# A change to a kernel

A Trainium2 kernel in Tile. Each change is traced through the code before it is run; then its result is given, and at the end why.

## The inputs

From the reference program:

~~~python
D_MODEL = 1024
BATCH = 1
SEQ = 512
DEPTH = 1
HEAD_DIM = 64
MEM_LEN = 256
GRID_W = 64
NA_HEADS = D_MODEL // (2 * HEAD_DIM)
NA_WIN_ROWS = 8
NA_WIN_COLS = 16
DIL_PAIRS = ((128, 1), (512, 4), (2048, 16))
DIL_GROUPS = len(DIL_PAIRS)
DIL_HEADS_PER_GROUP = D_MODEL // (4 * HEAD_DIM)
DIL_HEADS = DIL_GROUPS * DIL_HEADS_PER_GROUP
DIL_BLOCK = 128
MEM_HEADS = 4
T5_BUCKETS = 32
T5_MAX_DIST = 1024
N_GROUPS = 4
EXPERTS_PER_GROUP = 8
N_EXPERTS = N_GROUPS * EXPERTS_PER_GROUP
TOP_K = 2
D_EXPERT = D_MODEL // 2
MOE_BLOCK = 256
EPS = 1e-6
NEG_INF = -1e30
NA_W = NA_HEADS * HEAD_DIM
DIL_W = DIL_HEADS * HEAD_DIM
DIL_OUT_W = DIL_HEADS_PER_GROUP * HEAD_DIM
MEM_W = MEM_HEADS * HEAD_DIM
IN_COLS = 3 * NA_W + 3 * DIL_W + MEM_W
MIX_W = NA_W + DIL_OUT_W + MEM_W
IN_SPLITS = (NA_W, 2 * NA_W, 3 * NA_W, 3 * NA_W + DIL_W, 3 * NA_W + 2 * DIL_W, 3 * NA_W + 3 * DIL_W)
kernel_name = 'hybrid_natten_dilated_memory_hmoe_encoder'
_drawn_inputs = setup_inputs
def setup_inputs(seed: int = 0) -> dict:
    key = jax.random.key(seed)
    ks = jax.random.split(key, 18)
    f32 = jnp.float32
    def nrm(k, shape, sc):
        return jax.random.normal(k, shape, f32) * sc
    L = DEPTH
    return {
        'x': nrm(ks[0], (BATCH, SEQ, D_MODEL), 1.0),
        'mem': nrm(ks[1], (BATCH, MEM_LEN, D_MODEL), 1.0),
        'g_mix': 1.0 + nrm(ks[2], (L, D_MODEL), 0.02),
        'w_in': nrm(ks[3], (L, D_MODEL, IN_COLS), D_MODEL ** -0.5),
        'qk_gain': 1.0 + nrm(ks[4], (L, 3, 2, HEAD_DIM), 0.02),
        'na_rpb': nrm(ks[5], (L, NA_HEADS, 2 * NA_WIN_ROWS - 1, 2 * NA_WIN_COLS - 1), 0.1),
        't5_table': nrm(ks[6], (T5_BUCKETS, DIL_HEADS), 0.1),
        'g_mem': 1.0 + nrm(ks[7], (L, D_MODEL), 0.02),
        'w_mem_kv': nrm(ks[8], (L, D_MODEL, 2 * MEM_W), D_MODEL ** -0.5),
        'w_out': nrm(ks[9], (L, MIX_W, D_MODEL), MIX_W ** -0.5),
        'g_ffn': 1.0 + nrm(ks[10], (L, D_MODEL), 0.02),
        'w_r1': nrm(ks[11], (L, D_MODEL, N_GROUPS), D_MODEL ** -0.5),
        'b_r1': nrm(ks[12], (L, N_GROUPS), 0.01),
        'w_r2': nrm(ks[13], (L, D_MODEL, N_EXPERTS), D_MODEL ** -0.5),
        'b_r2': nrm(ks[14], (L, N_EXPERTS), 0.01),
        'w1': nrm(ks[15], (L, N_EXPERTS, D_MODEL, D_EXPERT), D_MODEL ** -0.5),
        'w3': nrm(ks[16], (L, N_EXPERTS, D_MODEL, D_EXPERT), D_MODEL ** -0.5),
        'w2': nrm(ks[17], (L, N_EXPERTS, D_EXPERT, D_MODEL), D_EXPERT ** -0.5),
    }
def setup_inputs(seed=0):
    import zlib
    import numpy as np
    out = dict(_drawn_inputs(seed))
    spreads = {}
    factors = {'g_mix': 3.76,
     'qk_gain': 4.464,
     'na_rpb': 2.933,
     't5_table': 3.163,
     'g_mem': 8.0,
     'b_r1': 23.648,
     'b_r2': 31.448,
     'g_ffn': 8.0}
    for name, (base, spread) in spreads.items():
        noise = np.random.default_rng([zlib.crc32(name.encode()), seed]).standard_normal(out[name].shape)
        drawn = base * np.exp(spread * noise) if base else spread * noise
        out[name] = jnp.asarray(drawn.astype(out[name].dtype))
    for name, factor in factors.items():
        out[name] = (out[name] * factor).astype(out[name].dtype)
    return out
~~~

## The kernel

This version passes the check below. Parts that the changes do not touch are left out, as marked.

~~~python
import math
from contextlib import ExitStack
import numpy as np
import concourse.bass as bass
import concourse.tile as tile
from concourse import mybir
from concourse.act_sets import SETS
from concourse.masks import make_identity
from concourse._compat import with_exitstack
F32 = mybir.dt.float32
F32R = mybir.dt.float32r
BF16 = mybir.dt.bfloat16
# ... lines 13 to 17 left out
PS = bass.MemoryType.PSUM
DR = bass.MemoryType.DRAM
P = 128
S = 512
D = 1024
KT = D // P
M = 256
NE = 32
NPAIR = 16
CAP = 64
FAR = 1024
# ... lines 29 to 35 stand in the diff
QA, KA, VA, QD, KD, VD, QM = 0, 512, 1024, 1536, 2304, 3072, 3840
@with_exitstack
def tile_encoder(ctx: ExitStack, tc, x, mem, g_mix, g_mem, g_ffk, w_in, w_kv, w_out, gains,
                 na_tab, dil_tab, w_r, b_r, w1, w3, w2, out):
    nc = tc.nc
    V = nc.vector
    cst = ctx.enter_context(tc.tile_pool(name="cst", bufs=1))
    drp = ctx.enter_context(tc.tile_pool(name="drp", bufs=1, space=DR))
    gov = drp.tile([S, NE], F32, name="gov")
    man = ExitStack()
    man.enter_context(tc.manual_schedule())
    def xtile(name, n=D):
# ... lines 48 to 54 stand in the diff
    gfk = cst.tile([P, 2, KT], F32, name="gfk")
    gn = cst.tile([P, 6], F32, name="gn")
    nc.scalar.add_instruction(mybir.InstLoadActFuncSet(
        name=nc.get_next_instruction_name(), engine=mybir.EngineType.Activation, ins=[], outs=[],
        act_func_set_id=LN_EXP))
    nc.scalar.dma_start(gx, g_mix)
    nc.scalar.dma_start(gn, gains)
    nc.scalar.dma_start(gm, g_mem)
    ident = cst.tile([P, P], F32, name="ident")
    make_identity(nc, ident)
    keep = ExitStack()
    r1 = keep.enter_context(tc.tile_pool(name="r1", bufs=1))
    def granule(kind, name, dt=F32):
        return big.tile([P, 4, 512], dt, name=name, tag=kind, bufs=BUFS[kind])
    att_stack = ExitStack()
    r3 = att_stack.enter_context(tc.tile_pool(name="r3", bufs=1, side="right"))
    for tag, n in (("kvm", 4), ("qTm", 4), ("dtmp", 2), ("vt", 2), ("vt", 2)):
        r3.tile([P, n * 256], F32, name="place", tag=tag, bufs=2 if tag == "vt" else 1)
    r2 = att_stack.enter_context(tc.tile_pool(name="r2", bufs=1, side="right"))
    wr = r2.tile([P, KT, 36], F32, name="wr")
    br = r2.tile([P, 36], F32, name="br")
# ... lines 76 to 80 left out
    pts, lgs = [0], set()
# ... lines 82 to 100 left out
    def advance(g):
        try:
            u = next(g)
            urgency[g] = 5 if u is None else u
        except StopIteration:
            active.remove(g)
    def phase():
        for g in sorted(active, key=lambda g: urgency.get(g, 5)):
            advance(g)
    def join(g):
        active.append(g)
# ... lines 112 to 124 left out
    def rstd_ops(st):
        return [
            ("V", 0.07, lambda: V.tensor_scalar(st[:, 1], st[:, 0], 1.0 / D, EPS, op0=ALU.mult, op1=ALU.add)),
            ("A", 0.1, lambda: nc.scalar.activation(st[:, 2], st[:, 1], AF.Ln)),
            ("A", 0.1, lambda: nc.scalar.activation(st[:, 2], st[:, 2], AF.Exp, scale=-0.5)),
            ("V", 0.07, lambda: V.tensor_mul(st[:, 3], st[:, 2], st[:, 2])),
            ("V", 0.07, lambda: V.tensor_mul(st[:, 3], st[:, 3], st[:, 1])),
            ("V", 0.07, lambda: V.tensor_scalar(st[:, 3], st[:, 3], -0.5, 1.5, op0=ALU.mult, op1=ALU.add)),
            ("V", 0.07, lambda: V.tensor_mul(st[:, 3], st[:, 3], st[:, 2])),
        ]
    def rstd_end(st):
# ... lines 136 to 163 stand in the diff
        def load(self, parts=1):
            self.raw = granule("g", "wc").rearrange("p a (b c) -> p (a b) c", c=2 * P)
            src = self.src[:, self.col:self.col + 2 * P].rearrange("(k p) c -> p k c", p=P)
# ... lines 167 to 205 stand in the diff
    def by_row(t):
        return t.rearrange("p (r c) -> p r c", r=8)
    def by_tok(t):
# ... lines 209 to 214 stand in the diff
        if not rot:
            return [(dst[:, n:n + P], src)]
        if a == 3:
            return [(dst[:, n + 64:n + P], src[:, 0:64]), (dst[:, 0:64], src[:, 64:P])]
        return [(dst[:, n + 64:n + P + 64], src)]
    def qk_post(g, a, p, gi, order, rot, fac, dst):
        r, rr = fac
        yield
        yield 0
        sq = r2.tile([P, 2 * P], F32, name="sq", tag="sq", bufs=1)
        raw = r2.tile([P, 4, 64], F32, name="raw", tag="raw", bufs=4)
        w = r2.tile([P, 3, 4], F32, name="rw", tag="rw", bufs=5)
        nc.scalar.activation(sq, p[:, 0:2 * P], AF.Square)
        nc.scalar.activation(raw.rearrange("p h d -> p (h d)"), p[:, 0:2 * P], AF.Copy)
        V.tensor_reduce(w[:, 0], sq.rearrange("p (h d) -> p h d", d=64), axis=AX.X, op=ALU.add)
        while not rows_ready:
            yield
        V.tensor_scalar(w[:, 0], w[:, 0], rr(a), EPS, op0=ALU.mult, op1=ALU.add)
        yield
        yield -3
        nc.scalar.activation(w[:, 1], w[:, 0], AF.Ln)
        nc.scalar.activation(w[:, 1], w[:, 1], AF.Exp, scale=-0.5)
        yield
        yield -1
        V.tensor_mul(w[:, 2], w[:, 1], w[:, 1])
        V.tensor_mul(w[:, 2], w[:, 2], w[:, 0])
        V.tensor_scalar(w[:, 2], w[:, 2], -0.5, 1.5, op0=ALU.mult, op1=ALU.add)
        V.scalar_tensor_tensor(w[:, 2], w[:, 2], r(a), w[:, 1], op0=ALU.mult, op1=ALU.mult)
        V.tensor_tensor(raw, raw, w[:, 2].unsqueeze(2).to_broadcast([P, 4, 64]), op=ALU.mult)
        yield 0
        yield from pt_wait()
        q = pt("qkT")
        for hp in range(2):
            nc.tensor.transpose(q[:, hp * P:(hp + 1) * P], raw[:, 2 * hp:2 * hp + 2].rearrange("p h d -> p (h d)"), ident)
        yield 2
        for hp in range(2):
            for d, s in places(dst[:, hp], q[:, hp * P:(hp + 1) * P], a, order, rot):
                nc.scalar.activation(d, s, AF.Copy, scale=gn[:, gi:gi + 1])
        g.left -= 1
# ... lines 254 to 258 left out
    def v_edge(g, p):
# ... lines 260 to 262 left out
        nc.scalar.activation(box_v["e"][0:64], p[0:64, 256:512].rearrange("p (h d) -> p h d", h=2), AF.Copy,
                             scale=fac[0:64, 2, 0, 0:1])
# ... lines 265 to 290 left out
    def softmax(lg, bias, lo, hi, pr, st, fill=True):
# ... lines 292 to 300 left out
        for j in range(2):
            src = pr[:, j, lo:hi] if bias is not None else lg[j][:, lo:hi]
            nc.scalar.activation(pr[:, j, lo:hi], src, AF.Exp, bias=st[:, j, 1:2], accum_out=st[:, j, 2:3])
    def chunks(hi):
        return [(c, min(P, hi - c)) for c in range(0, hi, P)]
    def transpose_p(pr, cs):
        q = pt("pT")
        for j in range(2):
            for n, (c, w) in enumerate(cs):
                o = (j * len(cs) + n) * P
                nc.tensor.transpose(q[:w, o:o + P], pr[:, j, c:c + w], ident)
        return q
    def evict_p(q, cs):
        m = len(cs)
        sv = r2.tile([P, 4, P], F32, name="pTs", tag="pT", bufs=2)[:, 0:2 * m].rearrange("p (j c) q -> p j c q", c=m)
        qv = q[:, 0:2 * m * P].rearrange("p (j c q) -> p j c q", j=2, c=m)
        if all(w == P for c, w in cs):
            V.tensor_copy(sv, qv)
        else:
            for n, (c, w) in enumerate(cs):
                V.tensor_copy(sv[:w, :, n], qv[:w, :, n])
        return sv
    def pv(acc, sv, v, cs):
        for n, (c, w) in enumerate(cs):
            for j in range(2):
                nc.tensor.matmul(acc[j * 64:(j + 1) * 64, :], v(n, j)[:w, :], sv[:w, j, n, :],
                                 start=(n == 0), stop=(n == len(cs) - 1), skip_group_check=True)
# ... lines 328 to 331 left out
        if g not in accs:
            accs[g] = bank("pv", 1, "acc")
        return accs[g]
    def ptile(name):
# ... lines 336 to 358 stand in the diff
        yield -2
        pr = ptile("pr")
        st = r2.tile([P, 2, 4], F32, name="st", tag="st", bufs=6)
        softmax(lg, bias, lo, hi, pr, st)
# ... lines 363 to 367 left out
        for j in range(2):
            V.tensor_scalar_mul(pr[:, j, lo:hi], pr[:, j, lo:hi], st[:, j, 3:4])
# ... lines 370 to 373 left out
        q = transpose_p(pr, chunks(hi))
        live[0] -= 1
        yield 0
        sv = evict_p(q, chunks(hi))
        yield 3
        acc = acc_of(g)
        place = slice(place * P, (place + 1) * P)
        pv(acc[:, place], sv, v, chunks(hi))
        yield
        after(acc, place)
        if last:
            turn[0] += 1
    dt = granule("b", "dt")
    qTd, kTd = {}, {}
    dil = {}
    def dil_unit(hp, g, i, left):
        yield from lg_wait(0, 1)
        if g == 0:
            lo, hi = (64, 256) if i == 0 else (0, 192) if i == 3 else (0, 256)
            ks = [(384, 128, 0), (0, 64, 128)] if i == 3 else [(128 * i + lo, hi - lo, lo)]
            lg = logits(qTd[0][:, hp], kTd[0][:, hp], i * P, ks)
# ... lines 395 to 484 left out
    def dil_pv(hp, g, i, box, turn_of, vready):
# ... lines 486 to 488 left out
        if g == 0:
            pr, lo, hi = dil[hp, 0, i]
# ... lines 491 to 499 left out
        if g == 0:
            cs = [(64, 64), (P, P)] if i == 0 else chunks(hi)
            q = transpose_p(pr, cs)
        else:
            q = pt("pT")
            for n in range(4):
                nc.tensor.transpose(q[:, n * P:(n + 1) * P], pr[:, n // 2, n % 2], ident)
# ... lines 507 to 515 left out
        else:
            for w in range(2):
                for j in range(2):
                    o = 256 * (w + 1) + (h0 + j) * 64
                    nc.tensor.matmul(acc[j * 64:(j + 1) * 64, i * P:(i + 1) * P], box_v["d"][:, i, o:o + 64], sv[:, w, j],
                                     start=(w == 0), stop=(w == 1), skip_group_check=True)
        yield
        if i == 3 and g == 1:
            tmp = r3.tile([P, 512], F32, name="dtmp", tag="dtmp", bufs=1)
            nc.scalar.activation(by_tok(tmp).rearrange("p s j -> p j s"), acc.rearrange("p (j s) -> p j s", j=4), AF.Copy)
            dil[hp, "tmp"] = tmp
            turn[0] += 1
        if i == 3 and g == 0:
            tmp = dil[hp, "tmp"]
            V.tensor_add(tmp, tmp, acc)
            turn[0] += 1
            yield
            yield
# ... lines 534 to 543 stand in the diff
        return [lambda a, i=i: fac[:, kind, i, a:a + 1] for i in range(2)]
    def qk(base, gi, order, rot, dd, key):
        def post(g, a, p):
            if key not in dd:
                dd[key] = qk_tile("qk")
# ... lines 549 to 556 stand in the diff
            mm["kv"] = r3.tile([P, 2, 2, M], F32, name="kvm", tag="kvm")
        return qk_post(g, a, p, 5, "nat", False, facs(4), mm["kv"][:, 0])
    def mem_v(g, a, p):
        return v_post(g, a, p, facs(4)[0], mm["kv"][:, 1, a])
    def mem_q(g, a, p):
        if "q" not in mm:
            mm["q"] = r3.tile([P, 2, S], F32, name="qTm", tag="qTm")
        return qk_post(g, a, p, 4, "col", False, facs(0), mm["q"])
    def dil_v(w):
        def post(g, a, p):
            if "d" not in box_v:
                t = xtile("vd")
                box_v["d"], box_v["row"], box_v["e"] = t[:, :, 0:768], t[:, :, 768:768 + P], t[:, 0:2, 768 + P:D]
            if w == 0 and a == 0:
                return v_edge(g, p)
            return v_post(g, a, p, facs(1 if w else 2)[0], box_v["d"][:, a, 256 * w:256 * (w + 1)])
        return Group(w_in, VD + 256 * w, post, "cls" if w else "rot")
    def na_v(n):
        def post(g, b, p):
# ... lines 576 to 578 left out
        return Group(w_in, VA + 256 * n, post, dims=True)
    qTd, kTd, qTa, kTa = {}, {}, {}, {}
    gq = [qk(QD, 2, "cls" if w else "nat", False, qTd, w) for w in range(3)]
    gk = [qk(KD, 3, "cls" if w else "nat", w == 0, kTd, w) for w in range(3)]
    km, vm = Group(w_kv, 0, mem_k, steps=2, rows=mT), Group(w_kv, M, mem_v, steps=2, rows=mT)
    qm = Group(w_in, QM, mem_q)
# ... lines 585 to 588 left out
    groups = [gq[0], gk[0], km, vm, qm, gq[1], gk[1], gq[2], gk[2], gv[0], gv[1], gv[2],
              aq[0], ak[0], av[0], aq[1], ak[1], av[1]]
    def room():
        return live[0] < NPR
    left = {0: [8], 1: [8]}
# ... lines 594 to 609 left out
    for hp in range(2):
        dil_logits(hp, 1)
        out_q.append((lambda hp=hp: left[hp][0] == 0, dil_merge(hp, boxes[hp])))
        for g in (1, 0):
            for i in range(4):
                out_q.append((lambda hp=hp: bool(boxes[hp]),
                              dil_pv(hp, g, i, boxes[hp], (T12 if g else T0)[hp], lambda: all(g.done for g in gv))))
    nab = {}
    na_order = [(hp, a) for hp in range(2) for a in range(4)] + [(hp, a) for a in range(4) for hp in (2, 3)]
    def na_prefetch(n):
        if n < len(na_order) and n not in nab:
            hp, a = na_order[n]
            lo, hi = NA_KEYS[a]
# ... lines 623 to 625 left out
            nc.scalar.dma_start(nab[n][:, :, 0:hi - lo],
                                na_tab[2 * hp:2 * hp + 2, :, NA_COL[a]:NA_COL[a] + hi - lo].rearrange("h p c -> p h c"))
    def na_unit(n, hp, a):
        lo, hi = NA_KEYS[a]
        ks = [(384, 128, 0), (0, 64, 128)] if a == 3 else [(128 * a + lo, hi - lo, lo)]
        def after(acc, place):
            mix_store(hp, acc[:, place], a)
            if hp == 3:
                done_last.append(a)
        yield from unit(TA[hp], a if hp < 2 else a % 2 * 2 + hp - 2, a, qTa[hp // 2][:, hp % 2], kTa[hp // 2][:, hp % 2], ks,
                        lambda j: nab[n][:, j], lo, hi,
                        lambda c, j: box_v["a"][:, (a + c) % 4, (2 * hp + j) * 64:(2 * hp + j + 1) * 64], lambda: av[hp // 2].done,
                        after, a == 3 and hp != 2, lambda: na_prefetch(n + 2))
    for n, (hp, a) in enumerate(na_order):
        soft_q.append((lambda hp=hp: ak[hp // 2].done and room(), na_unit(n, hp, a)))
    st = r2.tile([P, 4, 4], F32, name="rst", tag="rst", bufs=2)
    def rows_turn(a):
        q = [bank(f"lg{j}", 1, "rT") if a % 2 else pt("rT") for j in range(2)]
# ... lines 644 to 664 stand in the diff
            V.tensor_tensor_reduce(junk, x_sb[:, a], x_sb[:, a], 1.0, 0.0, ALU.mult, ALU.add, st[:, 0, a:a + 1])
        else:
            nc.scalar.activation(junk, x_sb[:, a], AF.Square, accum_out=st[:, 0, a:a + 1])
    rdr = drp.tile([S], F32, name="rdr")
    def fac_now():
        V.tensor_copy(fac[:, 0, 0], rstd_end(st))
        factor(0)
        rows_ready.append(True)
    def rows_late():
        yield
        q = rows_turn(2)
# ... lines 676 to 687 stand in the diff
        nc.scalar.dma_start(rdr.rearrange("(a p) -> p a", p=P), fac[:, 0, 0])
        for _ in range(4):
            yield
        nc.sync.dma_start(fac[:, 1, 0], rdr.rearrange("(s j) -> s j", j=4))
        nc.sync.dma_start(fac[:, 2, 0, 1:4], rdr[64:448].rearrange("(b p) -> p b", p=P))
        nc.sync.dma_start(fac[0:64, 2, 0, 0:1], rdr[448:512].rearrange("(p o) -> p o", o=1))
        for n, i, c, w in ((0, 0, 56, 8), (64, 0, 0, 8), (0, 1, 8, 16), (0, 2, 24, 16), (0, 3, 40, 16)):
            nc.sync.dma_start(fac[n:n + 8 * w, 3, 0, i:i + 1],
                                bass.AP(tensor=rdr.tensor, offset=rdr.offset + c, ap=[[1, w], [64, 8], [1, 1]]))
# ... lines 697 to 699 left out
    def factor(n):
        V.scalar_tensor_tensor(fac[:, n, 1], fac[:, n, 0], 1.0 / 64, fac[:, n, 0], op0=ALU.mult, op1=ALU.mult)
    mem_sb = granule("m", "mem_sb")
    ms = [[mem_sb[:, 2 * a + f] for f in range(2)] for a in range(2)]
    def mem_rows():
# ... lines 705 to 708 left out
        sm = r2.tile([P, 4, 4], F32, name="rst", tag="rst", bufs=2)
        for a in range(2):
            for f in range(2):
                junk = r2.tile([P, 512], BF16, name="junk", tag="pT", bufs=2)
                nc.scalar.activation(junk, ms[a][f], AF.Square, accum_out=sm[:, 0, 2 * f + a:2 * f + a + 1])
        for k in range(0, KT, 2):
# ... lines 715 to 717 left out
            for j in range(2):
                for a in range(2):
                    nc.tensor.transpose(q[:, (2 * j + a) * P:(2 * j + a + 1) * P],
                                        ms[a][(k + j) // 4][:, (k + j) % 4 * P:((k + j) % 4 + 1) * P], ident)
# ... lines 722 to 729 stand in the diff
                V.scalar_tensor_tensor(fac[:, 4, 1, 0:2], fac[:, 4, 0, 0:2], 1.0 / 64, fac[:, 4, 0, 0:2], op0=ALU.mult, op1=ALU.mult)
    def consts_late():
        yield
        nc.scalar.dma_start(wr, w_r.rearrange("(k p) c -> p k c", p=P))
        nc.scalar.dma_start(br, bass.AP(tensor=b_r.tensor, offset=b_r.offset, ap=[[0, P], [1, 36]]))
# ... lines 735 to 739 left out
        V.tensor_tensor(wr, wr, gfk[:, 1].unsqueeze(2).to_broadcast([P, KT, 36]), op=ALU.mult)
    def load_x(*rows, n=1):
        for a in rows:
# ... lines 743 to 750 stand in the diff
    groups[1].load()
    for a in range(2):
        for f in range(2):
# ... lines 754 to 774 stand in the diff
        wo_raw[n, hk] = t
    turns = [(pr, w) for pr in range(NPAIR) for w in range(3)]
    turns[-4], turns[-3] = turns[-3], turns[-4]
    order = [(pr, w, q, h) for pr, w in turns for q in range(2) for h in range(2)]
    order[2:6] = order[4:6] + order[2:4]
    wt, rings, loaded = {}, {}, [0]
    def w2_rows(e):
        return w2[e].rearrange("(p k) c -> p k c", k=4)
    def load_w(count=1):
        for _ in range(count):
            n = loaded[0]
            if n >= len(order):
                return
            loaded[0] += 1
            pr, w, q, h = order[n]
            e = pr + 16 * h
            kind = RING[n % len(RING)]
            if kind in BUFS:
                t = granule(kind, f"w{w}_{e}_{q}")
            else:
                t = rings[kind].tile([P, 4, 512], F32, name=f"w{w}_{e}_{q}", tag="ring" + kind, bufs=RING.count(kind))
            wt[pr, w, q, h] = t
            if w == 1 and pr == NPAIR - 1 and q == 1:
                for k in (0, 2) if h else ():
                    for i in range(2):
                        nc.sync.dma_start(wt[pr, w, q, i][:, k:k + 2], w3[pr + 16 * i].rearrange("(p k) c -> p k c", k=KT)[:, 4 + k:6 + k, :])
            elif w < 2:
                nc.sync.dma_start(t, (w1, w3)[w][e].rearrange("(p k) c -> p k c", k=KT)[:, 4 * q:4 * q + 4, :])
            elif n < len(order) - 2:
                nc.sync.dma_start(t, w2_rows(e)[:, :, q * 512:(q + 1) * 512])
            elif n == len(order) - 1:
# ... lines 806 to 820 stand in the diff
                post = g.products(a)
# ... lines 822 to 843 stand in the diff
        n = 0
        while not ready():
            step()
# ... lines 847 to 852 left out
    def small(name, shape, dt=F32):
        return rk.tile(shape, dt, name=name)
# ... lines 855 to 862 left out
    lg = r2.tile([P, 4, 36], F32, name="lgt")
# ... lines 864 to 871 left out
    nc.gpsimd.iota(iota, pattern=[[1, P]], base=1, channel_multiplier=0, allow_small_or_imprecise_dtypes=True)
    nc.gpsimd.iota(places_, pattern=[[FAR, 2], [1, CAP]], base=1, channel_multiplier=0, allow_small_or_imprecise_dtypes=True)
    nc.gpsimd.iota(eid, pattern=[[1, NE]], base=0, channel_multiplier=0, allow_small_or_imprecise_dtypes=True)
    nc.gpsimd.memset(half[:, 0:16], 0.0)
    nc.gpsimd.memset(half[:, 16:32], FAR / P)
    nc.gpsimd.iota(pos1, pattern=[[P, 4]], base=1, channel_multiplier=1, allow_small_or_imprecise_dtypes=True)
    nc.gpsimd.iota(down, pattern=[[-1, 4]], base=4, channel_multiplier=0, allow_small_or_imprecise_dtypes=True)
# ... lines 879 to 883 left out
    th, tl, Gs, first_x = [None] * 4, [None] * 4, [], []
# ... lines 885 to 895 left out
    def run_tasks():
        LAT = {"P": 0.15, "V": 0.13, "A": 0.2, "G": 0.15}
# ... lines 898 to 901 left out
        free, end, order, left = dict.fromkeys(LAT, 0.0), {}, [], list(tasks)
        for t in tasks:
            way(t)
        while left:
            best = None
            for t in left:
                if all(d in end for d in t.deps):
                    at = max([free[t.eng]] + [end[d] + (0 if d.eng == t.eng == "P" else LAT[d.eng] if d.eng == t.eng else 0.2) for d in t.deps])
                    key = (at, -t.way - LEAD * (3 - t.block))
# ... lines 911 to 922 left out
    LEAD = 1.0
    def route():
# ... lines 925 to 932 left out
        def rows(a):
# ... lines 934 to 939 left out
            def copy(n):
                if "tT" not in st:
                    st["tT"] = r3.tile([P, 2, 512], F32, name="tT", tag=("qTm", "kvm")[a % 2])
# ... lines 943 to 958 left out
            w = [task("V", 0.07, lambda: V.tensor_add(s[:, 0], sqs[:, a, 0:1], sqs[:, a, 1:2]), sq_done.get((a, 0)), sq_done.get((a, 1)))]
# ... lines 960 to 962 left out
            lgt = task("V", 0.17, lambda: V.scalar_tensor_tensor(lg[:, a], st["l"][:, 0:36], r, br, op0=ALU.mult, op1=ALU.add), rl, r_done)
            def high():
                if a < 3:
                    th[a], tl[a] = [qk_tile("th", F32R).rearrange("p a b -> p (a b)") for _ in range(2)]
# ... lines 967 to 983 left out
        def choose(a, lgt):
# ... lines 985 to 1021 left out
            for j in range(2):
                def slots(j=j):
# ... lines 1024 to 1034 left out
            E, eng, slow = (V, "V", 1) if a in ON_DVE else (nc.gpsimd, "G", 2)
# ... lines 1036 to 1069 left out
        for a, n in LISTED:
# ... lines 1071 to 1077 left out
            wop_prev.append(x_done[a, n])
            sq_done[a, n] = task("A", 0.62, lambda a=a, n=n: square(a, n), x_done[a, n])
        G_last = []
        for a in range(4):
            block[0] = a
            rows(a)
        task("P", 3.0, lambda: None, x_got[3, 1])
        run_tasks()
    ON_DVE = (3,)
# ... lines 1087 to 1094 left out
        if last:
            junk = r3.tile([P, 512], BF16, name="junk", tag="dtmp", bufs=1)
            nc.scalar.activation(junk, sl, AF.Square, accum_out=sqs[:, a, n:n + 1])
    pos = {}
# ... lines 1099 to 1125 stand in the diff
        def products():
            wo_products(a, n, (0, 1, 2, 3))
            join(wo_post(a, n, pos[n], True))
        until(lambda: a in done_last)
        step(products)
# ... lines 1131 to 1144 stand in the diff
    for tag, n, bufs in (("xT", 2, 6), ("u", 2, 1), ("uT", 2, 1), ("ringw", 8, 1), ("ringv", 8, 1)):
        for _ in range(bufs):
            wk_.tile([P, n * 256], F32, name="place", tag=tag, bufs=bufs)
    def scale_x(q, k0):
        xT = wk_.tile([P, 2, 2 * P], F32, name="xT", tag="xT", bufs=6)
        V.tensor_tensor(xT, q, gfk[:, 0, k0:k0 + 2].unsqueeze(2).to_broadcast([P, 2, 2 * P]), op=ALU.mult)
        return xT
    xT = [scale_x(q.rearrange("p (k s) -> p k s", k=2), 2 * i) for i, q in enumerate(first_x)]
    for a in range(4):
        V.tensor_scalar(slot[:, a], tb[0][:, 0:16], float(a * P), None, op0=ALU.subtract)
# ... lines 1155 to 1160 left out
    def one_hot(pr):
        ot = wk_.tile([P, 4, P], F32R, name="ot", tag="ot", bufs=2)
        V.tensor_tensor(ot, iota.unsqueeze(1).to_broadcast([P, 4, P]), slot[:, :, pr:pr + 1].to_broadcast([P, 4, P]), op=ALU.is_equal)
        return ot
    def spread(pr):
        G = G_tile()
        V.tensor_tensor(G, places_.unsqueeze(1).unsqueeze(1).to_broadcast([P, 4, 2, P]),
                        at[:, :, pr:pr + 2].unsqueeze(3).to_broadcast([P, 4, 2, P]), op=ALU.is_equal)
        return G
    def gather(G, k0):
        q = trp("xTp")
        for k in (k0, k0 + 1):
            for n, (t, a) in enumerate((t, a) for a in range(4) for t in (th, tl)):
# ... lines 1174 to 1178 left out
    def up_half(pr, w, q, p, between=()):
# ... lines 1180 to 1188 left out
    def up(pr, w, between=()):
# ... lines 1190 to 1217 left out
    G = Gs[0]
# ... lines 1219 to 1221 left out
    def gate_half(pr):
# ... lines 1223 to 1235 left out
        if pr % 2 == 0 and pr + 2 < NPAIR:
            G = spread(pr + 2)
        return u
    def hidden(pr, u):
# ... lines 1240 to 1253 left out
        uT = wk_.tile([P, 4, P], F32, name="uT", tag="uT", bufs=1)
# ... lines 1255 to 1281 left out
    def last_out(pr, uT):
# ... lines 1283 to 1310 left out
        while between:
            between.pop(0)()
# ... lines 1313 to 1326 left out
    for pr in range(NPAIR - 1):
        uT = hidden(pr, gate_half(pr))
        if pr == NPAIR - 2:
            u = gate_half(NPAIR - 1)
        expert_out(pr, uT)
# ... lines 1332 to 1336 left out
    man.close()
    moe.close()
    flag = nc.values_load(ovi[0:1, 0:1], min_val=0, max_val=2 * S)
    with tc.If(flag > 0):
# ... lines 1341 to 1351 stand in the diff
                    t = ov.tile([P, D], F32, name="ovt")
                    V.tensor_add(t, th[a], tl[a])
                    o = ov.tile([P, D], F32, name="ovo")
                    nc.sync.dma_start(o, x_rows(out, a))
                    tT = ov.tile([P, KT, P], F32, name="ovtT")
                    for k in range(KT):
                        q = ovs.tile([P, P], F32, name="ovq1")
                        nc.tensor.transpose(q, t[:, k * P:(k + 1) * P], ident)
                        V.tensor_scalar_mul(tT[:, k], q, gfk[:, 0, k:k + 1])
                    hp = []
# ... lines 1362 to 1368 stand in the diff
                    V.tensor_mul(u, u, hp[1])
                    uT = ov.tile([P, 4, P], F32, name="ovuT")
                    for f in range(4):
                        q = ovs.tile([P, P], F32, name="ovq1")
                        nc.tensor.transpose(q, u[:, f * P:(f + 1) * P], ident)
                        V.tensor_copy(uT[:, f], q)
# ... lines 1375 to 1381 stand in the diff
def _tables(na_rpb, t5_table):
    neg = np.float32(NEG)
    q = np.arange(P)
    cl, r = q // 8, q % 8
    rp = np.concatenate([na_rpb.reshape(8, 15 * 31), np.full((8, 1), neg, np.float32)], axis=1)
    parts = []
    for a, kc0, nk in ((0, 0, 23), (1, 8, 31), (3, 40, 24)):
# ... lines 1389 to 1394 left out
        parts.append(np.where(ok, ix, 465))
# ... lines 1396 to 1408 left out
    dil = np.concatenate([np.moveaxis(tp[i][:, :, 4 * g:4 * g + 4], 2, 0) for g, i in enumerate((i0, i1, i2))], axis=2)
# ... lines 1410 to 1424 left out
def kernel(**inputs):
# ... lines 1426 to 1431 left out
    for name, v in lay.items():
        arrays[f"in_{name}_dram"] = v
        args.append(nc.dram_tensor(f"in_{name}_dram", v.shape, mybir.dt.from_np(v.dtype), kind="ExternalInput").ap())
    args.append(nc.dram_tensor("out_0_dram", (S, D), F32, kind="ExternalOutput").ap())
# ... lines 1436 to 1439 left out
~~~

## The check

Each version is built for the chip and then run in the instruction-level simulator with its race detector on. The run must end, and the outputs must be finite and agree with the reference within bounds. A version can fail by a data race, a semaphore race, a deadlock, NaN or inf, wrong values, a read of memory that it has not written, or a refusal by the build. The simulator fills memory that was never written with NaN and refuses most reads of bytes that still belong to an earlier tile. Tile gives a tile its slot at its first write; tiles of one tag take their slots in the order in which the code first writes them, while other ready work may be reordered; a deadlock over slots is found when the kernel is built.

## Change 1, to the kernel above

~~~diff
--- before.py
+++ after.py
@@ -29,7 +29,7 @@
 F = 512
 EPS = 1e-6
 NEG = -1e30
-RING = "b q h h g g m m h h d e j k v w".split()
+RING = "f f f f b h h m g g g m d e v w".split()
 LN_EXP = [s.name for s in SETS].index("natural_log_exp_and_others")
 NA_KEYS = ((64, 248), (0, 248), (0, 248), (0, 192))
 NA_COL = (0, 184, 184, 432)
@@ -48,7 +48,7 @@
         return cst.tile([P, 4, n], F32, name=name, tag="x", padded_shape=[P, 4, D])
     rk = ctx.enter_context(tc.tile_pool(name="rk", bufs=1))
     big = ctx.enter_context(tc.tile_pool(name="big", bufs=1))
-    BUFS = {"q": 1, "g": 2, "h": 4, "b": 1, "m": 2}
+    BUFS = {"f": 4, "g": 3, "h": 2, "b": 1, "m": 2}
     x_sb = xtile("x_sb")
     gx = cst.tile([P, KT], F32, name="gx")
     gm = cst.tile([P, KT], F32, name="gm")
@@ -136,28 +136,14 @@
         for _, _, op in rstd_ops(st):
             op()
         return st[:, 3]
-    NW, NG = 7, 18
-    first_w = granule("q", "wq", F32R)
-    for tag in [f"mix{a}{c}" for a in range(3) for c in "hl"] + [f"w{i}" for i in range(4, 2 * NW)] + ["mix3h", "mix3l"]:
-        r1.tile([P, 512], F32R, name="place", tag=tag)
-    slots = [2 * NW - (8 * NG + 16) % (2 * NW)]
-    def pieces(n):
-        def piece():
-            i = slots[0] % (2 * NW)
-            slots[0] += 1
-            t = first_w[:, i] if i < 4 else r1.tile([P, 512], F32R, name="wp", tag=f"w{i}")
-            return t.rearrange("p (a b) -> p a b", b=n)
-        return [piece(), piece()]
-    def halves(src, dst, eng=None):
-        nc.scalar.activation(dst[0], src, AF.Copy)
-        (eng or nc.gpsimd).tensor_sub(dst[1], src, dst[0])
-        return dst
+    NG = 18
+    for tag in [f"mix{a}{c}" for a in range(4) for c in "hl"]:
+        r1.tile([P, 512], F32, name="place", tag=tag)
     amid, rows_ready = {}, []
     class Group:
         def __init__(self, src, col, post, order="nat", steps=4, rows=None, dims=False):
             self.src, self.col, self.post, self.order, self.steps, self.dims = src, col, post, order, steps, dims
             self.left, self.rows = steps, hT if rows is None else rows
-            self.hi, self.lo = [], []
         @property
         def done(self):
             return self.left == 0
@@ -167,39 +153,32 @@
             for i in range(0, KT, KT // parts):
                 ks = slice(i, i + KT // parts)
                 nc.sync.dma_start(self.raw[:, ks], src[:, ks])
-        def split(self, q, eng=None):
-            s = self.raw[:, 2 * q:2 * q + 2]
-            h, l = halves(s, pieces(2 * P), eng)
-            for k in range(2):
-                self.hi.append(h[:, k])
-                self.lo.append(l[:, k])
         def tokens(self, a):
             if self.order == "cls":
-                return [slice(a, S, 4)]
+                return [(h, 0, slice(a + 256 * h, min(a + 256 * (h + 1), S), 4)) for h in range(2)]
             if self.order == "rot":
-                return [slice(a * P - 64, a * P + 64)] if a else [slice(0, 64), slice(S - 64, S)]
-            return [slice(a * P, (a + 1) * P)]
+                if a == 0:
+                    return [(0, 0, slice(0, 64)), (0, 1, slice(S - 64, S))]
+                return [(h, 0, slice(a * P + 64 * h - 64, a * P + 64 * h)) for h in range(2)]
+            return [(h, 0, slice(a * P + 64 * h, a * P + 64 * h + 64)) for h in range(2)]
         def products(self, a):
             if not self.dims:
                 p = bank("pj", 2, "pj")
-                for n, tok in enumerate(self.tokens(a)):
+                toks = self.tokens(a)
+                for part in ([toks[:1], toks[1:]] if toks[1][1] else [toks]):
                     for k in range(KT):
                         amid.pop((a, k), lambda: None)()
-                        th, tl = self.rows["h"][k][:, tok], self.rows["l"][k][:, tok]
-                        o = p[0:th.shape[1], n * 2 * P:(n + 1) * 2 * P]
-                        nc.tensor.matmul(o, th, self.hi[k], start=(k == 0), stop=False)
-                        nc.tensor.matmul(o, th, self.lo[k], start=False, stop=False)
-                        nc.tensor.matmul(o, tl, self.hi[k], start=False, stop=(k == KT - 1))
+                        for h, n, tok in part:
+                            nc.tensor.matmul(p[h * 64:(h + 1) * 64, n * 2 * P:(n + 1) * 2 * P], self.rows[k][:, tok], self.raw[:, k],
+                                             start=(k == 0), stop=(k == KT - 1), skip_group_check=True)
                 return self.post(self, a, p)
             b, half = a // 2, a % 2
             if half == 0:
                 self.p = bank("pj", 2, "pj")
             for k in range(4 * half, 4 * half + 4):
-                h, l = self.hi[k][:, b * P:(b + 1) * P], self.lo[k][:, b * P:(b + 1) * P]
-                th, tl = self.rows["h"][k], self.rows["l"][k]
-                nc.tensor.matmul(self.p, h, th, start=(k == 0), stop=False)
-                nc.tensor.matmul(self.p, h, tl, start=False, stop=False)
-                nc.tensor.matmul(self.p, l, th, start=False, stop=(k == KT - 1))
+                for h in range(2):
+                    nc.tensor.matmul(self.p[h * 64:(h + 1) * 64, :], self.raw[:, k, b * P + h * 64:b * P + (h + 1) * 64], self.rows[k],
+                                     start=(k == 0), stop=(k == KT - 1), skip_group_check=True)
             return self.post(self, b, self.p) if half else None
     def by_col(t):
         return t.rearrange("p (c r) -> p r c", r=8)
@@ -209,6 +188,8 @@
         return t.rearrange("p (s j) -> p s j", j=4)
     def places(dst, src, a, order, rot):
         n = a * P
+        if order == "cls":
+            return [(dst.rearrange("p (j s) -> p s j", j=4)[:, 32 * a:32 * a + 32], by_tok(src))]
         if order == "col":
             d, s = by_col(dst)[:, 2 * a:2 * a + 2], src.rearrange("p (r c) -> p r c", r=2)
             return [(d[:, :, 8:64], s[:, :, 0:56]), (d[:, :, 0:8], s[:, :, 56:64])] if rot else [(d, s)]
@@ -336,23 +317,21 @@
         live[0] += 1
         return r2.tile([P, 2, 256], F32, name=name, tag="pr", bufs=NPR)
     NPR = 4
-    mixh, mixl, mixb = [None] * 8, [None] * 8, {}
-    done_last = []
-    def mix_tiles(k):
-        t = granule("m", "mixm", F32R)
-        for i in range(2):
-            mixh[k // 2 * 2 + i], mixl[k // 2 * 2 + i] = t[:, 2 * i], t[:, 2 * i + 1]
+    mixm, mixb = [None] * 8, {}
+    done_last, mix_done = [], set()
     def mix_store(k, src, a=None):
         if k < 4:
             if a not in mixb:
-                mixb[a] = [r1.tile([P, 4, P], F32R, name="mixb", tag=f"mix{a}{c}") for c in "hl"]
-            h, l = [t[:, k] for t in mixb[a]]
+                mixb[a] = r1.tile([P, 4, P], F32, name="mixb", tag=f"mix{a}h")
+            d = mixb[a][:, k]
         else:
-            if mixh[k] is None:
-                mix_tiles(k)
-            h, l = (mixh[k], mixl[k]) if len(src.shape) == 2 else (by_col(mixh[k]), by_col(mixl[k]))
-        nc.scalar.activation(h, src, AF.Copy)
-        V.tensor_sub(l, src, h)
+            if mixm[k] is None:
+                t = granule("m", "mixm")
+                for i in range(4):
+                    mixm[4 + i] = t[:, i]
+            mix_done.add(k)
+            d = mixm[k] if len(src.shape) == 2 else by_col(mixm[k])
+        nc.scalar.activation(d, src, AF.Copy)
     def unit(g, place, a, qT, kT, ks, bias, lo, hi, v, vready, after, last, then=None):
         yield from lg_wait(0, 1)
         lg = logits(qT, kT, a * P, ks)
@@ -534,10 +513,10 @@
             mix_store(4 + hp, by_row(tmp))
     def qk_tile(name, dt=F32):
         return big.tile([P, 2, S], dt, name=name, tag="qk", bufs=6)
-    hTg = {c: [granule("h", f"hT{c}{j}", F32R) for j in range(2)] for c in "hl"}
-    hT = {c: [g[:, k, :] for g in hTg[c] for k in range(4)] for c in "hl"}
-    mT2 = {c: [r1.tile([P, 2, M], F32R, name=f"mT{c}{q}", tag=f"mix{q}{c}") for q in range(4)] for c in "hl"}
-    mT = {c: [mT2[c][k // 2][:, k % 2, :] for k in range(KT)] for c in "hl"}
+    hTg = [granule("h", f"hT{j}") for j in range(2)]
+    hT = [g[:, k, :] for g in hTg for k in range(4)]
+    mT2 = [r1.tile([P, 2, M], F32, name=f"mT{q}", tag=f"mix{q}h") for q in range(4)]
+    mT = [mT2[k // 2][:, k % 2, :] for k in range(KT)]
     fac = cst.tile([P, 5, 2, 4], F32, name="fac")
     box_v = {}
     def facs(kind):
@@ -549,8 +528,8 @@
                 if base == QA:
                     na_prefetch(0)
                     na_prefetch(1)
-            return qk_post(g, a, p, gi, order, rot, facs(order == "cls"), dd[key])
-        return Group(w_in, base + key * 256, post, order)
+            return qk_post(g, a, p, gi, order, rot, facs(0), dd[key])
+        return Group(w_in, base + key * 256, post)
     mm = {}
     def mem_k(g, a, p):
         if "kv" not in mm:
@@ -644,21 +623,10 @@
         for k in range(KT):
             nc.tensor.transpose(q[k // 4][:, k % 4 * P:(k % 4 + 1) * P], x_sb[:, a, k * P:(k + 1) * P], ident)
         return q
-    def rows_split(a, q, *others):
-        others = list(others) + [lambda: None] * 4
-        ts = []
+    def rows_scale(a, q):
         for j in range(2):
-            t = r2.tile([P, 2, 256], F32, name="rt", tag="pr", bufs=NPR).rearrange("p a (b c) -> p (a b) c", c=P)
-            V.tensor_tensor(t, q[j].rearrange("p (b c) -> p b c", c=P), gx[:, 4 * j:4 * j + 4].unsqueeze(2).to_broadcast([P, 4, P]),
-                            op=ALU.mult)
-            ts.append(t)
-        hl = [[hTg[p][j][:, :, a * P:(a + 1) * P] for p in "hl"] for j in range(2)]
-        for j in range(2):
-            nc.scalar.activation(hl[j][0], ts[j], AF.Copy)
-            others[j]()
-        for j in range(2):
-            (nc.gpsimd if a else V).tensor_sub(hl[j][1], ts[j], hl[j][0])
-            others[2 + j]()
+            V.tensor_tensor(hTg[j][:, :, a * P:(a + 1) * P], q[j].rearrange("p (b c) -> p b c", c=P),
+                            gx[:, 4 * j:4 * j + 4].unsqueeze(2).to_broadcast([P, 4, P]), op=ALU.mult)
     def rows_squares(a):
         junk = r2.tile([P, D], BF16, name="junk", tag="pT", bufs=2)
         if a >= 2:
@@ -676,12 +644,12 @@
         yield
         rows_squares(2)
         rows_squares(3)
-        rows_split(2, q)
+        rows_scale(2, q)
         yield
         yield from lg_wait(0, 1)
         q = rows_turn(3)
         yield -1
-        rows_split(3, q)
+        rows_scale(3, q)
         fac_now()
         yield
         yield
@@ -722,8 +690,7 @@
             yield
             for j in range(2):
                 s = q[:, j * M:(j + 1) * M]
-                nc.scalar.activation(mT["h"][k + j], s, AF.Copy, scale=gm[:, k + j:k + j + 1])
-                V.scalar_tensor_tensor(mT["l"][k + j], s, gm[:, k + j:k + j + 1], mT["h"][k + j], op0=ALU.mult, op1=ALU.subtract)
+                nc.scalar.activation(mT[k + j], s, AF.Copy, scale=gm[:, k + j:k + j + 1])
             if k == 2:
                 V.tensor_add(sm[:, 0, 0:2], sm[:, 0, 0:2], sm[:, 0, 2:4])
                 V.tensor_copy(fac[:, 4, 0, 0:2], rstd_end(sm[:, :, 0:2]))
@@ -743,8 +710,8 @@
             for c in range(0, D, D // n):
                 nc.sync.dma_start(x_sb[:, a, c:c + D // n], x[a * P:(a + 1) * P, c:c + D // n])
     q = pt("warm")
-    for k in range(14):
-        nc.tensor.transpose(q[:, k % 4 * P:(k % 4 + 1) * P], ident, ident)
+    for k in range(10):
+        nc.tensor.matmul(q[:, k % 4 * P:(k % 4 + 1) * P], ident, ident, start=True, stop=True)
     load_x(0, n=2)
     groups[0].load(4)
     load_x(1, 2, 3)
@@ -754,21 +721,17 @@
             nc.sync.dma_start(ms[a][f], mem[a * P:(a + 1) * P, f * 512:(f + 1) * 512])
     for h in range(4):
         nc.sync.dma_start(dt[:, h], dil_tab[h])
-    q = rows_turn(0)
-    groups[0].split(0)
-    def split_rest():
-        groups[0].split(2, V)
-        groups[0].split(3)
-    rows_split(0, q, lambda: groups[0].split(1), *([lambda: None] * 2), split_rest)
+    groups[2].load()
+    rows_scale(0, rows_turn(0))
     def rows_next():
-        rows_split(1, rows_turn(1))
+        rows_scale(1, rows_turn(1))
         for g in range(3):
             V.tensor_scalar_mul(gn[:, 2 * g:2 * g + 1], gn[:, 2 * g:2 * g + 1], 0.125)
     for a in range(2):
         rows_squares(a)
     amid[0, 2] = rows_next
     active += [rows_late(), mem_rows()]
-    wo_raw, wo_parts, wo_big = {}, {}, {}
+    wo_raw = {}
     def load_wo(n, hk):
         t = granule("g", "wo")
         nc.sync.dma_start(t, w_out[hk * 512:(hk + 1) * 512, n * 512:(n + 1) * 512].rearrange("(k p) c -> p k c", p=P))
@@ -806,15 +769,7 @@
                 for f, c in ((slice(0, 4), 0), (slice(0, 2), 256), (slice(2, 4), 256)):
                     for i in range(2):
                         nc.sync.dma_start(wt[pr, w, q, i][:, f, c:c + 256], w2_rows(pr + 16 * i)[:, f, 512 + c:512 + c + 256])
-    def wo_split(n, k):
-        if n == 0:
-            dst = [t[:, 0] for t in pieces(512)]
-        else:
-            t = wo_big[k // 2]
-            dst = t[:, k % 2, :], t[:, 2 + k % 2, :]
-        wo_parts[n, k] = halves(wo_raw[n, k // 4][:, k % 4, :], dst)
-    loads = [g.load for g in groups[2:]] + [lambda n=n, hk=hk: load_wo(n, hk) for n, hk in ((0, 1), (1, 1), (0, 0))]
-    loads.pop(0)()
+    loads = [g.load for g in groups[3:]] + [lambda n=n, hk=hk: load_wo(n, hk) for n, hk in ((0, 1), (1, 1), (0, 0))]
     for n, g in enumerate(groups):
         for a in range(g.steps):
             def products():
@@ -822,22 +777,13 @@
                 if post:
                     active.append(post)
             def before():
-                qs = range(a * 4 // g.steps, (a + 1) * 4 // g.steps)
-                if n == 0:
-                    qs = ((), (0,), (1, 2), (3,))[a]
-                for q in qs:
-                    if g is groups[-1]:
-                        wo_split(0, 4 + q)
-                    else:
-                        groups[n + 1].split(q)
                 if a == g.steps - 1:
                     loads.pop(0)()
                 if n == 5 and a == 0:
                     active.append(consts_late())
+                    load_w(4)
             step(products, before)
-    for k in (2, 3, 0, 1):
-        wo_big[k] = granule("h", "wob", F32R)
-    load_w()
+    load_w(4)
     def x_rows(dram, a, n=D):
         return bass.AP(tensor=dram.tensor, offset=dram.offset + 16 * a * D, ap=[[D, 16], [64 * D, 8], [1, n]])
     def until(ready):
@@ -1099,27 +1045,22 @@
     def wo_products(a, n, ks):
         p = pos[n] = bank("pj", 2, "wop")
         for k in ks:
-            h, l = wo_parts[n, k]
-            mh, ml = [t[:, k] for t in mixb[a]] if k < 4 else (mixh[k][:, a * P:(a + 1) * P], mixl[k][:, a * P:(a + 1) * P])
-            nc.tensor.matmul(p, mh, h, start=(k == ks[0]), stop=False)
-            nc.tensor.matmul(p, mh, l, start=False, stop=False)
-            nc.tensor.matmul(p, ml, h, start=False, stop=(k == ks[-1]))
+            for h in range(2):
+                m = mixb[a][:, k, h * 64:(h + 1) * 64] if k < 4 else mixm[k][:, a * P + h * 64:a * P + (h + 1) * 64]
+                nc.tensor.matmul(p[h * 64:(h + 1) * 64, :], m, wo_raw[n, k // 4][:, k % 4],
+                                 start=(k == ks[0]), stop=(k == ks[-1]), skip_group_check=True)
     def ready(ks):
-        return lambda: all(mixh[k] for k in ks)
+        return lambda: all(k in mix_done for k in ks)
     for n in range(2):
         for a in range(4):
             def products():
                 wo_products(a, n, (4, 5, 6, 7))
                 join(wo_post(a, n, pos[n], False))
             def before():
-                for w, k in (((1, 4 + a),), ((0, a), (1, a)))[n]:
-                    wo_split(w, k)
                 if a == 3 and n == 0:
                     load_wo(1, 0)
-                if a == 0 and n == 1:
+                if a == 3 and n == 1:
                     load_w()
-                if a == 3 and n == 1:
-                    load_w(4)
             until(ready((4, 5, 6, 7)))
             step(products, before)
     for a, n in FIRST:
@@ -1131,14 +1072,14 @@
     until(lambda: not active)
     assert not soft_q and not out_q
     route()
-    load_w(2)
+    load_w(3)
     keep.close()
     moe = ExitStack()
     ring_ = moe.enter_context(tc.tile_pool(name="ringd", bufs=1, reuse_waits="tile"))
-    for kind in "dejk":
+    for kind in "de":
         rings[kind] = ring_
         ring_.tile([P, 4, 512], F32, name="place", tag="ring" + kind)
-    load_w(4)
+    load_w(2)
     att_stack.close()
     wk_ = moe.enter_context(tc.tile_pool(name="wk", bufs=1, side="right", reuse_waits="tile"))
     rings["v"] = rings["w"] = wk_
@@ -1341,11 +1282,13 @@
         with tc.tile_pool(name="ov", bufs=1) as ov, tc.tile_pool(name="ovps", bufs=1, space=PS) as ovs:
             with tc.For_i(0, NE) as e:
                 ws = []
-                for w, (src, kk) in enumerate(((w1, KT), (w3, KT), (w2, 4))):
-                    t = ov.tile([P, kk, KT * 512 // kk], F32, name=f"ow{w}")
-                    nc.sync.dma_start(t, src[bass.ds(e, 1)].rearrange("o (p k) c -> p (o k) c", k=kk) if w < 2
-                                      else src[bass.ds(e, 1)].rearrange("o (k p) c -> p (o k) c", p=P))
-                    ws.append(t)
+                for src in (w1, w3):
+                    for q in range(2):
+                        t = granule("f", "ow")
+                        nc.sync.dma_start(t, src[bass.ds(e, 1)].rearrange("o (p k) c -> p (o k) c", k=KT)[:, 4 * q:4 * q + 4])
+                        ws.append(t)
+                w2t = ov.tile([P, 4, D], F32, name="ow2")
+                nc.sync.dma_start(w2t, w2[bass.ds(e, 1)].rearrange("o (k p) c -> p (o k) c", p=P))
                 for a in range(4):
                     gv = ov.tile([P, 1], F32, name="gv")
                     nc.sync.dma_start(gv, gov[a * P:(a + 1) * P, bass.ds(e, 1)])
@@ -1362,7 +1305,7 @@
                     for w in range(2):
                         p = ovs.tile([P, F], F32, name=f"ovh{w}")
                         for k in range(KT):
-                            nc.tensor.matmul(p, tT[:, k], ws[w][:, k], start=(k == 0), stop=(k == KT - 1))
+                            nc.tensor.matmul(p, tT[:, k], ws[2 * w + k // 4][:, k % 4], start=(k == 0), stop=(k == KT - 1))
                         hp.append(p)
                     u = ov.tile([P, F], F32, name="ovu")
                     nc.scalar.activation(u, hp[0], AF.Silu)
@@ -1375,7 +1318,7 @@
                     for n in range(2):
                         y = ovs.tile([P, 512], F32, name="ovy")
                         for f in range(4):
-                            nc.tensor.matmul(y, uT[:, f], ws[2][:, f, n * 512:(n + 1) * 512], start=(f == 0), stop=(f == 3))
+                            nc.tensor.matmul(y, uT[:, f], w2t[:, f, n * 512:(n + 1) * 512], start=(f == 0), stop=(f == 3))
                         V.scalar_tensor_tensor(o[:, n * 512:(n + 1) * 512], y, gv, o[:, n * 512:(n + 1) * 512],
                                                op0=ALU.mult, op1=ALU.add)
                     nc.sync.dma_start(x_rows(out, a), o)
~~~

### Trace

1. Diff inventory.
 - `RING`: new 16-entry list; `BUFS` drops q, adds f=4, g 2→3, h 4→2.
 - r1: the `w{i}` tags go, eight `mix{a}{c}` tags stay. `pieces`, `halves`, `split` are gone.
 - `Group.tokens`/`products`: fp32 operands, two 64-row halves of one `pj` bank.
 - `places`: new "cls" branch. `qk` groups all project in natural order with `facs(0)`.
 - `mixm`, `mix_done`, `mixb`, `hT`, `mT`: one fp32 copy each instead of high/low.
 - `rows_scale` replaces `rows_split`; the warm-up uses matmuls.
 - `loads` starts at `groups[3:]`; `load_w` counts become 4, 4, 1, 3, 2.
 - `wo_products` reads `wo_raw`. Overflow: w1/w3 go into four "f" granules, w2 into `w2t`.

2. Token slices. "cls", a=3: h=0 gives `slice(3, 259, 4)`, 3..255, 64 tokens; h=1 gives `slice(259, 512, 4)`, 259..511, 64 tokens. Each half fills `p[h*64:(h+1)*64]`, so row s holds token 4s+3. "rot", a=2: 192..255 and 256..319. "rot", a=0: 0..63 at columns 0:256 and 448..511 at columns 256:512, both on rows 0:64, which is what `v_edge` reads at `p[0:64, 256:512]`. "nat", a=1 with 256 memory rows: 128..191, 192..255. All in range.

3. Does one half's `start` wipe the other's partial sum? The Trainium skill's PSUM page says that a first matmul clears bits over the bank in the 32-partition quadrants it writes. Half 0 touches quadrants 0-1, half 1 quadrants 2-3, so interleaving by k is harmless. For "rot", a=0 the two groups do share quadrants; the test `if toks[1][1]` splits them into two complete k loops, so the second `start` clears only bits of a finished sum whose data stays. `dims` groups: `self.p[h*64:...]` with a 64-column stationary slice and a 512-column moving operand fills exactly one bank; halves 0 and 1 of the k range go to the same `self.p`, with start at k=0 and stop at 7.

4. The "cls" query/key reorder. Now `a` is a block of 128 natural tokens. Token 128a+4s'+j must go to column 128j+32a+s'. `dst.rearrange("p (j s) -> p s j", j=4)[:, 32*a:32*a+32]` has shape [P,32,4], and `by_tok(src)` gives [P,32,4] indexed (s', j). The columns agree, and a=3 ends at s=127. The norm factors must then be per natural row: `facs(0)`, both halves of which `fac_now` fills before `rows_ready`. "cls" is never used with `rot` true, so the early return skips nothing.

5. Lifetime of `raw`. Before, `split` consumed it early; now products of every step read it. Groups 0, 1, 2 hold the three g slots. At the last step of group n, `before` loads group n+3 into group n's slot. If `before` preceded the products in code, the slot would still have a later reader. The body of `step` is left out, but the old kernel decides it: with 14 pieces and 8 per group, the fourth split of group n+1, in `before` at a=3, overwrote group n's first pair. When that index was below 4, the write went straight into a slice of `first_w`. Products at a=3 read that pair, so a version with right values must emit products first. Hence all readers of group n's `raw` precede the reload.

6. Count of g. `loads` holds 15 groups plus 3 `load_wo` = 18 entries for 18 groups. Group 17 loads wo(0,0). Slots then: wo(0,1), wo(1,1), wo(0,0). wo(1,0) comes at n=0, a=3, after the last reader of wo(0,1). Ring entry 8 (g) comes at n=1, a=3, after wo(1,1). Entries 9 and 10 follow `route()`, when the k 0..3 products are emitted. No slot is asked for before its readers exist.

7. The other ring kinds. Entries 0-3 (f) are free granules. Entry 4 (b) replaces `dt` at the same point where the old first `load_w()` replaced it. Entries 5 and 6 (h) follow the last group's products, so `hT` is finished in code. Entry 7 (m) comes after `mem_sb`, transposed before the first memory group. `mixm` is meant to be written before entry 7, and entry 11 follows `route()`. Does an early w7 change this? The memory query group is number 4 of 18, so the memory heads should have stored long before; their lines are left out.

8. Alignment after `route()`: 4+4+1=9, `load_w(3)` loads entries 9, 10, 11 (g g m), `load_w(2)` loads 12 and 13, d and e, whose `rings` entries have just been set. Entries 14 and 15 (v, w) need `wk_`. The later `load_w` calls are left out. At this point 14 are loaded against 12 before, with 16 slots; whether an unseen bulk call overshoots is not visible and cannot carry a verdict.

9. Space. Granules of 8 KiB: 10 become 12, +16 KiB. r1: 18 tiles of 2 KiB become 8, −20 KiB. Net smaller during attention. In the expert phase d and e take 16 KiB, exactly what r1 gave back, against 32 KiB for d, e, j, k; total 96+16 equals 80+32. Overflow: `ov` drops 32 KiB, since "f" lives in `big`, which is still open.

10. Is every new operand written first? `hTg[j][:, :, a*P:(a+1)*P]` is [P,4,128], as is `q[j]` and the broadcast `gx`; VectorE takes one PSUM input there. `hT[k]` columns are written at the old `rows_split` points: rows 0 before the loop, rows 1 through `amid[0, 2]` within group 0's first block, rows 2 and 3 in `rows_late`. Group 0 is natural order, so block a needs only rows a. `mT[k+j]` is an ACTIVATE with scale out of PSUM, legal. `mixb[a]` takes tag `mix{a}h` after `mT2[a]`; its readers, groups 2 and 3, are long emitted.

11. `ready(ks)`. One `mixm` tile sets all four names at once, so the old test on names would pass too soon; `mix_done.add(k)` sits in the call that emits the write, so products wait for all of 4..7. `by_col(mixm[k])` and `by_row(tmp)` are both [P,8,64].

12. `wo_products`: stationary `mixb[a][:, k, h*64:...]` or `mixm[k][:, a*P + h*64:...]`, 64 columns, moving `wo_raw[n, k//4][:, k%4]`, 512 columns. Row k*128+p of `w_out` matches. Values are full fp32, no less accurate than the split sum.

13. Overflow: `ws[2*w + k//4][:, k%4]` equals old `ws[w][:, k]`, as granule q holds k 4q..4q+3 of `(p k)`. Four "f" tiles per trip, four slots.

14. Queue cycles. SP's load for group 3 waits for TensorE on group 0. Group 0's evacuation into `sq` and `raw` precedes the `rows_ready` wait, and `fac_now` needs no SP transfer, so nothing closes a loop. Of the groups, only those from group 9 on want the factor DMAs behind those loads.

15. Weighing. No printed line yields a fault. The riskiest new access is the reload of a g slot while `raw` is still a matmul operand; it is closed by products being emitted ahead of `loads.pop(0)()`. What remains open is slot pressure in unseen expert-phase loads, which would show as a build-time deadlock. The forecast is a pass.

Verdict before the run: it passes the check (chance of passing: 70 in 100).

### Result

The version passed the check. It also gave the right result on a Trainium2 chip.

## Why change 1 passed

A near version was refused by the build:

~~~text
ValueError: Not enough space for pool "ringd" with 32 kb per partition, max_allocated=0 in MemoryType.SB. There was 28.09375 kb per partition left
  Pool allocated at kernel.py:1078
  line 1378, in kernel: tile_encoder(tc, *args)
~~~

From that version to this one (the hunks that bear on the fault; 4 others are left out):

~~~diff
--- before.py
+++ after.py
@@ -30,5 +30,5 @@
 EPS = 1e-6
 NEG = -1e30
-RING = "f f f b h h m g g g m d e j k v w".split()
+RING = "f f f f b h h m g g g m d e v w".split()
 LN_EXP = [s.name for s in SETS].index("natural_log_exp_and_others")
 NA_KEYS = ((64, 248), (0, 248), (0, 248), (0, 192))
@@ -49,5 +49,5 @@
     rk = ctx.enter_context(tc.tile_pool(name="rk", bufs=1))
     big = ctx.enter_context(tc.tile_pool(name="big", bufs=1))
-    BUFS = {"f": 3, "g": 3, "h": 2, "b": 1, "m": 2}
+    BUFS = {"f": 4, "g": 3, "h": 2, "b": 1, "m": 2}
     x_sb = xtile("x_sb")
     gx = cst.tile([P, KT], F32, name="gx")
@@ -1077,8 +1077,8 @@
     moe = ExitStack()
     ring_ = moe.enter_context(tc.tile_pool(name="ringd", bufs=1, reuse_waits="tile"))
-    for kind in "dejk":
+    for kind in "de":
         rings[kind] = ring_
         ring_.tile([P, 4, 512], F32, name="place", tag="ring" + kind)
-    load_w(4)
+    load_w(2)
     att_stack.close()
     wk_ = moe.enter_context(tc.tile_pool(name="wk", bufs=1, side="right", reuse_waits="tile"))
~~~

The change could most easily have broken over SBUF space where `ringd` is opened. A granule `[P, 4, 512]` in fp32 takes 8 KiB per partition.

The near version had `BUFS = {"f": 3, "g": 3, "h": 2, "b": 1, "m": 2}`, which is 11 granules or 88 KiB, and `for kind in "dejk":`, which asks for 32 KiB. The message says 28.09375 KiB were left, so that pool was 3.90625 KiB too large.

The passing version moves one ring place from `ringd` into `big` as a fourth "f" granule and drops another from the ring. `big` then holds 12 granules, 96 KiB. Taking the other allocations as equal, 20.09375 KiB are left, and `for kind in "de":` needs only 16 KiB. That loop keeps the pool inside the space, with 4.09375 KiB to spare by this sum.

The `RING` line agrees: it lists four "f" and no "j" or "k", so no entry asks for a kind without a place. The kernel before the change spent 80 + 32 KiB on these two, and this one spends 96 + 16 KiB, the same 112 KiB; the near version spent 120 KiB.

The rule that a pool must fit in what is left comes from the message; the sizes come from the code.

The trace in hindsight. Step 9 decided it: "96+16 equals 80+32" recounts to 112 KiB on both sides, where the near version needed 120.

Step 5 has a false generalisation: "Products at a=3 read that pair". A `dims` group at a=3 has `half` 1 and reads k 4 to 7, while the first pair is k 0 and 1. The other four-step groups read all k at a=3, so the inferred order stands.

Step 14 says too flatly that "`fac_now` needs no SP transfer". `fac_now` uses the sums that `rows_squares` takes of `x_sb`, and `load_x` fills `x_sb` with `nc.sync.dma_start`. Those loads are issued before the load for group 3, so they close no loop.

Step 5 inferred the body of `step`, which is left out; step 7 rested on left-out memory lines, and step 8 on unseen `load_w` calls. The pass settles, for the build and the simulated run, that their slots cause no deadlock.

To carry over. When ring buffers move between a pool that stays open and one opened later, add granules and ring places together and compare the sum with the passing kernel's at the point where the later pool opens.
